# A change to a kernel

A Trainium2 kernel in Tile for eight cores. Each change is traced through the code before it is run; then its result is given, and at the end why.

## The inputs

From the reference program:

~~~python
D_MODEL = 1024
BATCH = 1
SEQ = 256
DEPTH = 2
N_META = 16
N_EVEN = (DEPTH + 1) // 2
N_ODD = DEPTH // 2
EPS = 1e-6
CONV_CH = D_MODEL // 2
CONV_WIDTH = 31
SB_HEADS = 8
SB_HEAD_DIM = 64
SB_WIDTH = SB_HEADS * SB_HEAD_DIM
Q_BLOCK = 128
EVEN_IN = 2 * CONV_CH + 3 * SB_WIDTH
EVEN_MIX = CONV_CH + SB_WIDTH
LRU_WIDTH = 1408
LRU_BLOCKS = 16
LRU_BLOCK_DIM = LRU_WIDTH // LRU_BLOCKS
LRU_CONV_WIDTH = 4
LRU_C = 8.0
D_FF = 2688
N_EXPERTS = 8
TOP_K = 2
D_FF_EXPERT = 3584
kernel_name = 'hybrid_conv_stickbreak_rglru_moe'
~~~

## The kernel

This version passes the check below. Parts that the changes do not touch are left out, as marked.

~~~python
import numpy as np
import ml_dtypes
import concourse.bass as bass
from concourse import mybir
AF = mybir.ActivationFunctionType
ALU = mybir.AluOpType
BF = mybir.dt.bfloat16
F32 = mybir.dt.float32
I32 = mybir.dt.int32
EPS = 1e-6
GROUPS = [list(range(8))]
ALL = ("core_a", "core_b", "hbm")
LNEXP = "natural_log_exp_and_others"
T = 272
NT = 34
CAP = 256
def input_shard_spec():
    return {
        "conv_w": (None, None, ALL),
        "conv_b": (None, ALL),
        "ffn_w_gate": (None, None, ALL),
        "ffn_w_up": (None, None, ALL),
        "ffn_w_down": (None, ALL, None),
# ... lines 24 to 35 left out
def _constants():
# ... lines 37 to 45 left out
    cols["iota"] = np.broadcast_to(np.arange(CAP)[None], (128, CAP)).astype(np.float32)
    cols["valid"] = ((p < NT) & ~((p < 16) & (np.arange(8)[None] == 0))).astype(np.float32)
# ... lines 48 to 50 left out
    for k, v in cols.items():
        off[k] = (o, v.shape[1])
        o += v.shape[1]
        arrays.append(v)
    return off, np.concatenate(arrays, axis=1).astype(ml_dtypes.bfloat16), np.eye(128).astype(ml_dtypes.bfloat16)
def kernel(tc, ins, outs):
    nc = tc.nc
    sy, ac, ve, po, pe = nc.sync, nc.scalar, nc.vector, nc.gpsimd, nc.tensor
    out = outs[0]
    pid = nc.partition_id()
    SYNC = mybir.DependencyInfo(mybir.DependencyClass.Sync, mybir.DependencyReason.DATA)
    off, carr, iarr = _constants()
    ctab = nc.inline_tensor(carr, name="ctab")
    itab = nc.inline_tensor(iarr, name="itab")
    def after(late, early):
        tc.add_manual_dep(late.ins, early.ins.name, SYNC, reason="pace")
    with (
        tc.sbuf_pool(name="cst", bufs=1) as cst,
        tc.sbuf_pool(name="big", bufs=1) as big,
        tc.psum_pool(name="ps", bufs=7) as psp,
        tc.psum_pool(name="pw", bufs=1) as pswarm,
        tc.manual_schedule(),
    ):
        def bank(dt=F32):
            return psp.tile([128, 512 if dt == F32 else 1024], dt, name="bank")
        MU, MD, R0 = 57344, 2 * 57344, 3 * 57344
        LAY = {
# ... lines 78 to 86 stand in the diff
                LAY[nm] = base
                base += (size + 31) // 32 * 32
            return base
        lay(R0, ("junk", 2048), ("sq", 544), ("rq", 1088), ("qh", 1088), ("zc", 1728), ("sp", 864), ("ww", 864),
# ... lines 91 to 101 stand in the diff
                if name in LAY:
                    return big.tile(shape, dt, name=name, offset=LAY[name])
                return cst.tile(shape, dt, name=name)
        act = wts = Arena()
        ident = cst.tile([128, 128], BF, name="ident")
        C = cst.tile([128, carr.shape[1]], BF, name="C")
        xt = act.tile([128, 3, 1024], BF, name="xt")
# ... lines 109 to 114 stand in the diff
        rwf = cst.tile([128, 8, 8], F32, name="rwf")
        def cc(name, rows=128, lo=0, n=None):
            o, w = off[name]
# ... lines 118 to 136 stand in the diff
                out=win[:, :, slot * 64:(slot + 1) * 64],
# ... lines 138 to 148 stand in the diff
            po.dma_start(out=vecB[r:r + n, 0:w_], in_=ins[nm][0].rearrange("(r c) -> r c", c=w_))
        po.dma_start(out=vecB[48:56, 0:88], in_=ins["lru_conv_w"][0].rearrange("j (b c) -> (j b) c", c=88))
        T_ = {}
        mgt, mut, mdt = [None] * 7, [None] * 7, [None] * 14
        def simple(nm, shape, view, src):
            def go():
                if nm not in T_:
                    T_[nm] = wts.tile(shape, BF, name=nm)
                return view(T_[nm]), src
            return go
        def gu(fc, kh, t):
            def go():
                lst, nm, o = ((mgt, "moe_w_gate", 0), (mut, "moe_w_up", MU))[t]
                if lst[fc] is None:
                    lst[fc] = big.tile([128, 8, 512], BF, name=f"{nm}{fc}", offset=o + fc * 8192)
                src = ins[nm][0, 0, kh * 512:(kh + 1) * 512, fc * 512:(fc + 1) * 512]
                return lst[fc][:, kh * 4:(kh + 1) * 4, :], src.rearrange("(k p) f -> p k f", p=128)
            return go
        def down(fp):
            def go():
                mdt[fp] = big.tile([128, 2, 1024], BF, name=f"md{fp}", offset=MD + fp * 4096)
                src = ins["moe_w_down"][0, 0, fp * 256:(fp + 1) * 256, :]
                return mdt[fp][:], src.rearrange("(f p) n -> p f n", p=128)
            return go
        wod, wid = ins["w_out_even"], ins["w_in_odd"]
        loads = []
        for h in range(2):
            for q in range(2):
                loads.append(simple("wo", [128, 8, 1024], lambda t, h=h, q=q: t[h * 64:(h + 1) * 64, q * 4:(q + 1) * 4, :],
                                    wod[0, h * 512 + q * 256:h * 512 + (q + 1) * 256, :].rearrange("(r p) n -> p r n", p=64)))
        for nm, inm in (("fg", "ffn_w_gate"), ("fu", "ffn_w_up")):
            loads.append(simple(nm, [128, 8, 336], lambda t: t[:], ins[inm][0].rearrange("(k p) f -> p k f", p=128)))
        loads.append(simple("fd", [112, 3, 1024], lambda t: t[:], ins["ffn_w_down"][0].rearrange("(k p) n -> p k n", p=112)))
        for h, base in ((1, 1408), (0, 0)):
            loads.append(simple("wio", [128, 8, 352], lambda t, h=h: t[:, :, h * 176:(h + 1) * 176],
                                wid[0, :, bass.ds(pid * 176 + base, 176)].rearrange("(k p) c -> p k c", p=128)))
        n_early = len(loads)
        loads.append(simple("woo", [88, 2, 1024], lambda t: t[:], ins["w_out_odd"][0].rearrange("(k p) n -> p k n", p=88)))
        loads.append(simple("gr", [88, 2, 88], lambda t: t[:], ins["gate_r_w"][0].rearrange("b i j -> i b j")))
        loads.append(simple("gi", [88, 2, 88], lambda t: t[:], ins["gate_i_w"][0].rearrange("b i j -> i b j")))
        loads.append(lambda: (rw[:], ins["router_w"][0].rearrange("(k p) e -> p k e", p=128)))
        loads += [gu(fc, kh, t) for fc in range(6) for kh in range(2) for t in range(2)]
        loads += [down(fp) for fp in (8, 9, 10, 11)]
        loads += [gu(6, kh, t) for kh in range(2) for t in range(2)]
        loads += [down(fp) for fp in (12, 13, 2, 3, 4, 5, 6, 7, 0, 1)]
        load_at = [0]
        def prefetch(n, dep):
            for i in range(n):
                if load_at[0] < len(loads):
                    o, src = loads[load_at[0]]()
                    load_at[0] += 1
                    d = sy.dma_start(out=o, in_=src)
                    if i == 0 and dep is not None:
                        after(d, dep)
        def exchange(dst, src, **pattern):
            shared = dict(shared_ins=[src], shared_outs=[dst]) if "reduce" in pattern else dict(shared_outs=[dst])
            with tc.collective(replica_groups=GROUPS, sems=1, **shared) as col:
                (recv,) = col.sems
                inc = col.remote_dma_broadcast_einops(dst, src, remote_sem=recv, **pattern)
                col.wait_inc(recv, inc, acquire=[dst])
# ... lines 209 to 216 stand in the diff
        c512 = cst.tile([64, 64], BF, name="c512")
        nones = cst.tile([128, 128], BF, name="nones")
# ... lines 219 to 228 stand in the diff
        junk2 = act.tile([128, 1024], BF, name="junk2")
        upad = act.tile([128, 304], BF, name="upad")
        vtok = act.tile([128, 3, 64], BF, name="vtok")
        xn = act.tile([128, 3, 1024], BF, name="xn")
        selw = act.tile([128, 528], BF, name="selw")
        sel = act.tile([128, 3, NT], BF, name="sel")
        ve.memset(ssq[:], 1.0)
        ve.memset(cd[:], 1.0 / 1024)
        ve.memset(c512[:], 1.0 / 512)
        ve.memset(nones[:], -1.0)
        ve.memset(upad[:], 0.0)
        ve.memset(vtok[:], 0.0)
        ve.memset(selw[:], 0.0)
# ... lines 242 to 256 stand in the diff
                o = i * T
                pe.transpose(b[:, o:o + 128], xn[:, 0, k * 128:(k + 1) * 128], idt())
                pe.transpose(b[:, o + 128:o + 256], xn[:, 1, k * 128:(k + 1) * 128], idt())
# ... lines 260 to 275 stand in the diff
        for k in range(8):
            pe.matmul(G2[:, 0:T], win[:, k, 128:256], xT[:, k, :], start=k == 0, stop=k == 7)
        sq = act.tile([128, T], BF, name="sq")
        ac.activation(sq[:], G1[:, 0:T], AF.Square)
        mq = bank()
        pe.matmul(mq[:, 0:T], cc("bd64"), sq[:], start=True, stop=True)
        vps = bank()
        for i, (o, n) in enumerate(((0, 128), (128, 128), (256, 16))):
            for k in range(8):
                pe.matmul(vps[0:n, i * 64:(i + 1) * 64], xT[:, k, o:o + n], win[:, k, 256:320], start=k == 0, stop=k == 7)
# ... lines 286 to 288 left out
        ve.tensor_scalar(out=sg[:], in0=G2[64:128, 0:T], scalar1=-40.0, scalar2=None, op0=ALU.max)
        ac.activation(sg[:], sg[:], AF.Exp, scale=-1.0)
        qh = act.tile([64, 2, T], BF, name="qh")
        ve.scalar_tensor_tensor(out=qh[:, 0, :], in0=G1[0:64, 0:T], scalar=gq8[:], in1=rq[0:64, :], op0=ALU.mult, op1=ALU.mult)
        ve.tensor_tensor(out=qh[:, 1, :], in0=G1[64:128, 0:T], in1=rq[64:128, :], op=ALU.mult)
        ac.activation(sg[:], sg[:], AF.Ln, bias=1.0)
        ac.activation(sg[:], sg[:], AF.Exp, scale=-1.0)
        zz = bank()
        W = 432
        pe.matmul(zz[:, 0:W], idt(), cc("mask"), start=True, stop=False, skip_group_check=True)
        pe.matmul(zz[:, 0:272], qh[:, 1, 0:128], qh[:, 0, :], start=False, stop=False, skip_group_check=True)
        pe.matmul(zz[:, 272:416], qh[:, 1, 128:256], qh[:, 0, 128:272], start=False, stop=False, skip_group_check=True)
        pe.matmul(zz[0:16, 416:432], qh[:, 1, 256:272], qh[:, 0, 256:272], start=False, stop=True, skip_group_check=True)
        zc = act.tile([128, W], F32, name="zc")
        sp = act.tile([128, W], BF, name="sp")
        ve.tensor_scalar(out=zc[:], in0=zz[:, 0:W], scalar1=40.0, scalar2=None, op0=ALU.min)
        ac.activation(zc[:], zc[:], AF.Exp)
        ac.activation(zc[:], zc[:], AF.Ln, bias=1.0)
        ve.tensor_tensor(out=upad[0:64, 30:30 + T], in0=G2[0:64, 0:T], in1=sg[:], op=ALU.mult)
        po.tensor_copy(out=upad[64:128, 29:29 + T], in_=upad[0:64, 30:30 + T])
        ve.tensor_copy(out=vtok[:, 0:2, :], in_=vps[:, 0:128].rearrange("p (s d) -> p s d", d=64))
        ve.tensor_copy(out=vtok[0:16, 2, :], in_=vps[0:16, 128:192])
        xo = bank()
        for m in range(8):
            for i, n in ((0, 128), (1, 128), (2, 16)):
# ... lines 314 to 331 stand in the diff
        pe.matmul(ops[64:128, 256:272], vtok[:, 2, :], ww[:, 416:432], start=False, stop=True, skip_group_check=True)
        vb = bank(BF)
        pe.transpose(vb[:, 0:64], vecB[:, :], idt(64, 64))
        ac.copy(mix[64:128, :], ops[64:128, 0:T])
# ... lines 336 to 341 stand in the diff
        warm(10)
        lm = bank()
        for r in range(8):
            pe.matmul(lm[0:64, 0:NT], c512[:], mixr[0:64, r, :], start=r == 0, stop=r == 7)
        warm(2)
        xc = act.tile([64, 8, NT], F32, name="xc")
        b1 = ve.tensor_tensor(out=xc[:], in0=mixr[0:64, :, :], in1=lm[0:64, 0:NT].unsqueeze(1).to_broadcast([64, 8, NT]), op=ALU.subtract)
        prefetch(3, b1)
        wo = T_["wo"]
        lsq = act.tile([64, 8, NT], BF, name="lsq")
        ac.activation(lsq[:], xc[:], AF.Square)
        lv = bank()
        for r in range(8):
            pe.matmul(lv[0:64, 0:NT], c512[:], lsq[:, r, :], start=r == 0, stop=r == 7)
        warm(6)
        ve.tensor_tensor(out=xc[:], in0=xc[:], in1=vTB[0:64, 24:32].unsqueeze(2).to_broadcast([64, 8, NT]), op=ALU.mult)
        lrs = act.tile([64, NT], F32, name="lrs")
        rsqrt_small(lrs[:], lv[0:64, 0:NT], lrs[:])
        ac.preload_act_table_set("silu_and_others")
        ve.tensor_tensor(out=xc[:], in0=xc[:], in1=lrs[:].unsqueeze(1).to_broadcast([64, 8, NT]), op=ALU.mult)
        ve.tensor_tensor(out=xc[:], in0=xc[:], in1=vTB[0:64, 32:40].unsqueeze(2).to_broadcast([64, 8, NT]), op=ALU.add)
        ac.activation(mixr[0:64, :, :], xc[:], AF.Silu)
        ac.preload_act_table_set(LNEXP)
        wps = bank()
# ... lines 366 to 369 left out
        ve.tensor_tensor(out=h1[:], in0=wps[:, 0:T].rearrange("p (m t) -> p m t", t=NT), in1=xown[:], op=ALU.add)
        def norm_stats(h, name):
            sq = act.tile([128, 8, NT], BF, name="sqn" + name)
            ac.activation(sq[:], h[:], AF.Square)
            st = bank()
            for m in range(8):
                pe.matmul(st[:, 0:NT], cd[:], sq[:, m, :], start=m == 0, stop=m == 7)
            rs = act.tile([128, NT], F32, name="rs" + name)
            rsqrt_small(rs[:], st[:, 0:NT], rs[:])
            return rs
        def norm(h, g0, name, dt=BF):
            hg = act.tile([128, 8, NT], F32, name="hg" + name)
            ve.tensor_tensor(out=hg[:], in0=h[:], in1=vTB[:, g0:g0 + 8].unsqueeze(2).to_broadcast([128, 8, NT]), op=ALU.mult)
            rs = norm_stats(h, name)
            hn = act.tile([128, 8, NT], dt, name="hn" + name)
            ve.tensor_tensor(out=hn[:], in0=hg[:], in1=rs[:].unsqueeze(1).to_broadcast([128, 8, NT]), op=ALU.mult)
            return hn
        def gather_all(hn, name):
            hall = act.tile([128, 8, 8, NT], BF, name="hall" + name)
# ... lines 389 to 405 stand in the diff
        po.memset(Pm[:], 0.0)
        fg, fu, fd = T_["fg"], T_["fu"], T_["fd"]
        hid = act.tile([112, 3, T], BF, name="hid")
        for f in range(3):
            gp, up = bank(), bank()
            for k in range(8):
                pe.matmul(gp[0:112, 0:T], fg[:, k, f * 112:(f + 1) * 112], hall1[:, :, k, :], start=k == 0, stop=k == 7)
            for k in range(8):
                pe.matmul(up[0:112, 0:T], fu[:, k, f * 112:(f + 1) * 112], hall1[:, :, k, :], start=k == 0, stop=k == 7)
            sl = act.tile([112, T], F32, name=f"sl{f}")
            b2 = ac.activation(sl[:], gp[0:112, 0:T], AF.Silu)
            if f == 0:
                prefetch(9, b2)
            ve.tensor_tensor(out=hid[:, f, :], in0=sl[:], in1=up[0:112, 0:T], op=ALU.mult)
        ac.preload_act_table_set(LNEXP)
        send1 = act.tile([128, 8, 8, NT], BF, name="send1")
        for m in range(8):
            dp = bank()
            for f in range(3):
                pe.matmul(dp[:, 0:T], fd[:, f, m * 128:(m + 1) * 128], hid[:, f, :], start=f == 0, stop=f == 2)
            srcv = dp[:, 0:T].rearrange("p (s t) -> p s t", t=NT)
            if m % 2 == 0:
                ve.tensor_copy(out=send1[:, :, m, :], in_=srcv)
            else:
                ac.copy(send1[:, :, m, :], srcv)
        warm(14)
        h2, b3 = reduce_to_owner(send1, h1, "2")
        prefetch(1, b3)
        hn2 = norm(h2, 8, "2")
        ac.preload_act_table_set("gelu_apprx_tanh_and_others")
        hall2 = gather_all(hn2, "2")
        warm(14)
        wio, woo, gr, gi = T_["wio"], T_["woo"], T_["gr"], T_["gi"]
        xpad = act.tile([88, 2, 3 + T], BF, name="xpad")
        po.memset(xpad[:], 0.0)
# ... lines 441 to 508 stand in the diff
            else:
                ac.copy(send2[:, :, m, :], srcv)
        warm(14)
        h3, b5 = reduce_to_owner(send2, h2, "3")
        prefetch(2, b5)
        hn3 = norm(h3, 16, "3", F32)
        hb3 = act.tile([128, 8, NT], BF, name="hb3")
        ac.copy(hb3[:], hn3[:])
        po.tensor_copy(out=rwf[:], in_=rw[:])
        lp = bank()
        for m in range(8):
            pe.matmul(lp[0:NT, 0:8], hn3[:, m, :], rwf[:, m, :], start=m == 0, stop=m == 7)
# ... lines 521 to 551 stand in the diff
        ve.tensor_tensor_scan(out=cin[:], data0=onz[:], data1=mk_[:], initial=0.0, op0=ALU.mult, op1=ALU.add)
        cex = act.tile([NT, 8], BF, name="cex")
        ve.tensor_tensor(out=cex[:], in0=cin[:], in1=mk_[:], op=ALU.subtract)
        pp = bank()
        pe.matmul(pp[0:NT, 0:8], cc("us", NT, 0, NT), mkb[:], start=True, stop=False)
        pe.matmul(pp[0:NT, 0:8], cc("ones34", NT, 0, NT), cex[:], start=False, stop=True)
        pt = bank()
        pe.matmul(pt[0:NT, 0:8], cc("ones34", NT, 0, NT), mkb[:], start=True, stop=True)
        pos = act.tile([NT, 8], F32, name="pos")
        ve.scalar_tensor_tensor(out=pos[:], in0=pp[0:NT, 0:8], scalar=1.0, in1=mk_[:], op0=ALU.add, op1=ALU.mult)
        ve.tensor_scalar(out=pos[:], in0=pos[:], scalar1=-1.0, scalar2=None, op0=ALU.add)
        cnt = act.tile([1, 4], F32, name="cnt")
        cni = act.tile([1, 4], I32, name="cni")
        ve.tensor_reduce(out=cnt[:, 0:1], in_=pt[0:1, 0:8], axis=mybir.AxisListType.X, op=ALU.add)
# ... lines 566 to 571 stand in the diff
        xcmp = act.tile([128, 8, CAP], BF, name="xcmp")
        po.memset(xcmp[:], 0.0)
        ytm = act.tile([128, 2, 1024], BF, name="ytm")
        def dyn(ap):
            return ap.shape_from_register(shr)
        MB = [bank() for _ in range(4)]
        for b_ in MB:
            ve.memset(b_[:, 0:CAP], 0.0)
        for m in range(8):
            gp = MB[m % 4]
            for r in range(8):
                pe.matmul(dyn(gp[:, 0:CAP]), htall[:, r, m * 128:(m + 1) * 128], dyn(Pm[:, r, :]), start=r == 0, stop=r == 7)
            if m % 2 == 0:
# ... lines 585 to 602 stand in the diff
                hidm.append(big.tile([128, 4, CAP], BF, name=f"hidm{fc}", offset=LAY["hidm0"] if fc == 0 else (fc - 1) * 8192))
            for k in range(8):
                pe.matmul(dyn(gp[:, 0:CAP]), mgt[fc][:, k, fo * 128:(fo + 1) * 128], dyn(xcmp[:, k, :]), start=k == 0, stop=k == 7)
            for k in range(8):
                pe.matmul(dyn(up[:, 0:CAP]), mut[fc][:, k, fo * 128:(fo + 1) * 128], dyn(xcmp[:, k, :]), start=k == 0, stop=k == 7)
            sl = act.tile([128, CAP], F32, name=f"sm{f % 2}")
# ... lines 609 to 615 stand in the diff
            for s in range(2):
                pe.transpose(yb[:, s * 128:(s + 1) * 128], yTs[m][:, s * 128:(s + 1) * 128], idt())
            ve.tensor_copy(out=ytm[:, :, m * 128:(m + 1) * 128], in_=yb[:, 0:256].rearrange("p (s d) -> p s d", s=2))
        def combine(m):
            op = bank()
            for s in range(2):
# ... lines 622 to 629 stand in the diff
                pe.matmul(dyn(yp[:, 0:CAP]), mdt[f // 2][:, f % 2, m * 128:(m + 1) * 128], dyn(hidm[f // 4][:, f % 4, :]), start=f == 0, stop=f == 27)
                if f == 8 and m >= 1:
                    scatter(m - 1)
                if f == 18 and m >= 1:
                    combine(m - 1)
                    if m == 4:
                        send_half(0)
            yTs[m] = act.tile([128, CAP], BF, name=f"yT{m % 2}")
# ... lines 638 to 647 stand in the diff
        otok = act.tile([NT, 1024], BF, name="otok")
        ve.tensor_copy(out=otok[:, 0:512], in_=tb[0:NT, 0:512])
        ac.copy(otok[:, 512:1024], tb[0:NT, 512:1024])
        otall = act.tile([NT, 8, 1024], BF, name="otall")
        exchange(otall[:], otok[:], repeat="R p f -> S p R f")
        sy.dma_start(out=out[0, 18:256, :].rearrange("(r j) d -> j r d", j=NT), in_=otall[:, 1:8, :])
        ac.dma_start(out=out[0, 0:18, :], in_=otall[16:34, 0, :])
~~~

## The check

Each version is built for the chip and then run in the instruction-level simulator with its race detector on. The run must end, and the outputs must be finite and agree with the reference within bounds. A version can fail by a data race, a semaphore race, a deadlock, NaN or inf, wrong values, a read of memory that it has not written, or a refusal by the build. The simulator fills memory that was never written with NaN and refuses most reads of bytes that still belong to an earlier tile. Tile gives a tile its slot at its first write; tiles of one tag take their slots in the order in which the code first writes them, while other ready work may be reordered; a deadlock over slots is found when the kernel is built.

## Change 1, to the kernel above

~~~diff
--- before.py
+++ after.py
@@ -78,9 +78,9 @@
             "wo": MD, "xt": MD + 16384, "win": MD + 22528, "xT": MD + 27648,
             "fg": MD + 32768, "fu": MD + 38144, "fd": MD + 43520, "wio": MD + 49664, "xn": MD + 49664,
             "woo": 49152, "junk2": 53248, "gg": 106496, "tr": 108672, "ti": 110848,
-            "htall": MD + 16384, "Pm": MD, "PG": MD + 4096,
-            "send3a": MU, "send3b": MU + 2176, "rs4a": MU + 4352, "rs4b": MU + 4896, "otok": MU + 5440,
-            "of": MU + 7488, "otall": MU + 8192,
+            "htall": MD + 16128, "Pm": MD, "PG": MD + 4096,
+            "send3a": MU, "send3b": MU + 2176, "rv4a": MU + 4352, "rv4b": MU + 6528, "otok": MU + 8704,
+            "of": MU + 10752, "otall": MU + 16384,
         }
         def lay(base, *items):
             for nm, size in items:
@@ -91,11 +91,13 @@
             ("upad", 608), ("mix", 544), ("vtok", 384), ("dw", 2048), ("sg", 1088), ("selw", 1056), ("sel", 204),
             ("mixr", 544), ("xown", 1088))
         lay(R0, ("xc", 1088), ("lsq", 544), ("lrs", 136))
+        for i in ("1", "2", "3"):
+            LAY["hg" + i], LAY["sqn" + i] = 55296, 56384
         for i in ("1", "2"):
             lay(R0, ("hall" + i, 4352), ("send" + i, 4352))
-        lay(R0 + 8704, ("hid", 1632), ("sl0", 1088), ("sl1", 1088), ("sl2", 1088))
-        lay(R0 + 8704, ("xpad", 1100), ("dl", 1408), ("xcv", 1088), ("aa", 2176), ("e2", 2176), ("yl", 1088))
-        lay(R0, ("htok", 2048), ("xcmp", 4096), ("GT", 1088), ("sm0", 1024), ("sm1", 1024), ("ytm", 4096), ("yT0", 512),
+        lay(R0 + 8704, ("hid", 1632), ("sl0", 1088), ("sl1", 1088), ("sl2", 1088), ("recv2", 4352))
+        lay(R0 + 8704, ("xpad", 1100), ("dl", 1408), ("xcv", 1088), ("aa", 2176), ("e2", 2176), ("yl", 1088), ("recv3", 4352))
+        lay(R0, ("htok", 2080), ("xcmp", 4096), ("GT", 1088), ("sm0", 1024), ("sm1", 1024), ("ytm", 4096), ("yT0", 512),
             ("yT1", 512), ("hidm0", 2048))
         class Arena:
             def tile(self, shape, dt, name):
@@ -109,6 +111,7 @@
         win = wts.tile([128, 8, 320], BF, name="win")
         vecA = cst.tile([32, 128], BF, name="vecA")
         vecB = cst.tile([64, 128], BF, name="vecB")
+        vTG = cst.tile([128, 8], F32, name="vTG")
         vTA = cst.tile([128, 32], F32, name="vTA")
         vTB = cst.tile([128, 64], F32, name="vTB")
         rw = cst.tile([128, 8, 8], BF, name="rw")
@@ -118,19 +121,20 @@
             return C[0:rows, o + lo:o + (w if n is None else lo + n)]
         def idt(rows=128, n=128):
             return ident[0:rows, 0:n]
-        po.memset(vecA[:], 0.0)
-        po.memset(vecB[:], 0.0)
+        vecG = cst.tile([8, 128], BF, name="vecG")
+        wrm = cst.tile([128, 512], BF, name="wrm")
+        EPSB = cst.tile([128, 1], F32, name="EPSB")
+        ve.memset(wrm[:], 0.0)
+        ve.memset(EPSB[:], EPS)
+        ve.memset(vecA[:], 0.0)
+        ve.memset(vecB[:], 0.0)
+        ac.dma_start(out=xt[:, 1, :], in_=ins["x"][0, 112:240, :])
+        sy.dma_start(out=xt[16:128, 0, :], in_=ins["x"][0, 0:112, :])
+        ac.preload_act_table_set(LNEXP)
         sy.dma_start(out=xt[0:16, 0, :], in_=ins["meta_tokens"][:, :])
-        sy.dma_start(out=xt[16:128, 0, :], in_=ins["x"][0, 0:112, :])
-        ac.dma_start(out=xt[:, 1, :], in_=ins["x"][0, 112:240, :])
         sy.dma_start(out=xt[0:16, 2, :], in_=ins["x"][0, 240:256, :])
-        ac.dma_start(out=ident[:], in_=itab[:, :])
-        po.dma_start(out=vecA[0:8, :], in_=ins["mix_norm_even"][0].rearrange("(r c) -> r c", c=128))
-        po.dma_start(out=vecA[8:23, :], in_=ins["conv_w"][0, 0:30, :].rearrange("(i j) c -> i (j c)", j=2))
-        po.dma_start(out=vecA[23:24, 0:64], in_=ins["conv_w"][0, 30:31, :])
-        po.dma_start(out=vecA[24:25, 0:64], in_=ins["conv_b"][:, :])
-        po.dma_start(out=vecA[25:26, 0:64], in_=ins["q_norm_g"][:, :])
-        po.dma_start(out=vecA[26:27, 0:64], in_=ins["k_norm_g"][:, :])
+        po.dma_start(out=ident[:], in_=itab[:, :])
+        po.dma_start(out=vecG[:], in_=ins["mix_norm_even"][0].rearrange("(r c) -> r c", c=128))
         wi = ins["w_in_even"]
         def load_win(eng, slot, base):
             eng.dma_start(
@@ -138,11 +142,16 @@
                 in_=wi[0, :, bass.ds(pid * 64 + base, 64)].rearrange("(k p) c -> p k c", p=128),
             )
         load_win(sy, 0, 1024)
-        load_win(ac, 1, 1536)
+        load_win(sy, 1, 1536)
         load_win(sy, 2, 0)
-        load_win(ac, 3, 512)
-        ac.dma_start(out=C[:], in_=ctab[:, :])
+        load_win(sy, 3, 512)
+        sy.dma_start(out=C[:], in_=ctab[:, :])
         load_win(sy, 4, 2048)
+        po.dma_start(out=vecA[0:15, :], in_=ins["conv_w"][0, 0:30, :].rearrange("(i j) c -> i (j c)", j=2))
+        po.dma_start(out=vecA[15:16, 0:64], in_=ins["conv_w"][0, 30:31, :])
+        po.dma_start(out=vecA[16:17, 0:64], in_=ins["conv_b"][:, :])
+        po.dma_start(out=vecA[17:18, 0:64], in_=ins["q_norm_g"][:, :])
+        po.dma_start(out=vecA[18:19, 0:64], in_=ins["k_norm_g"][:, :])
         for r, nm, w_, n in ((0, "ffn_norm_even", 128, 8), (8, "mix_norm_odd", 128, 8), (16, "ffn_norm_odd", 128, 8),
                              (24, "conv_ln_g", 64, 8), (32, "conv_ln_b", 64, 8), (40, "lru_conv_b", 88, 2),
                              (42, "gate_r_b", 88, 2), (44, "gate_i_b", 88, 2), (46, "lru_lambda", 88, 2)):
@@ -209,8 +218,6 @@
         def rsqrt_small(dst, src_ps, tmp):
             ac.activation(tmp, src_ps, AF.Ln, bias=EPSB[0:tmp.shape[0], :])
             ac.activation(dst, tmp, AF.Exp, scale=-0.5)
-        EPSB = cst.tile([128, 1], F32, name="EPSB")
-        wrm = cst.tile([128, 512], BF, name="wrm")
         wps_ = pswarm.tile([128, 512], F32, name="wps_")
         ones = cst.tile([128, 128], BF, name="ones")
         cd = cst.tile([128, 128], BF, name="cd")
@@ -219,10 +226,7 @@
         def warm(n):
             for _ in range(n):
                 pe.matmul(wps_[:], wrm[:, 0:128], wrm[:], start=True, stop=True, skip_group_check=True)
-        ve.memset(EPSB[:], EPS)
-        ve.memset(wrm[:], 0.0)
-        ac.preload_act_table_set(LNEXP)
-        warm(8)
+        warm(15)
         ssq = act.tile([128, 3], F32, name="ssq")
         rst = act.tile([128, 3], F32, name="rst")
         junk = act.tile([128, 1024], BF, name="junk")
@@ -242,15 +246,15 @@
         xT = act.tile([128, 8, T], BF, name="xT")
         ac.activation(junk[:], xt[:, 0, :], AF.Square, accum_out=ssq[:, 0:1])
         ve.scalar_tensor_tensor(out=junk2[:], in0=xt[:, 1, :], scalar=1.0, in1=xt[:, 1, :], op0=ALU.mult, op1=ALU.mult, accum_out=ssq[:, 1:2])
-        ac.activation(junk[0:16, :], xt[0:16, 2, :], AF.Square, accum_out=ssq[0:16, 2:3])
+        ve.scalar_tensor_tensor(out=junk2[0:16, :], in0=xt[0:16, 2, :], scalar=1.0, in1=xt[0:16, 2, :], op0=ALU.mult, op1=ALU.mult, accum_out=ssq[0:16, 2:3])
         ac.activation(rst[:], ssq[:], AF.Ln, scale=1.0 / 1024, bias=EPSB[:])
         ac.activation(rst[:], rst[:], AF.Exp, scale=-0.5)
         ve.tensor_copy(out=selw[:, 256:384], in_=ident[:])
         vb = bank(BF)
-        pe.transpose(vb[:, 0:32], vecA[:, :], idt(32, 32))
+        pe.transpose(vb[:, 0:8], vecG[:, :], idt(8, 8))
+        ve.tensor_copy(out=vTG[:], in_=vb[:, 0:8])
         for i, n in ((0, 128), (1, 128), (2, 16)):
             ve.tensor_scalar(out=xn[0:n, i, :], in0=xt[0:n, i, :], scalar1=rst[0:n, i:i + 1], scalar2=None, op0=ALU.mult)
-        ve.tensor_copy(out=vTA[:], in_=vb[:, 0:32])
         for g, ks in enumerate(((0, 1, 2), (3, 4, 5), (6, 7))):
             b = bank(BF)
             for i, k in enumerate(ks):
@@ -260,16 +264,19 @@
                 pe.transpose(b[:, o + 256:o + 272], xn[0:16, 2, k * 128:(k + 1) * 128], idt(16, 16))
             for i, k in enumerate(ks):
                 if k % 2 == 0:
-                    ac.activation(xT[:, k, :], b[:, i * T:(i + 1) * T], AF.Copy, scale=vTA[:, k:k + 1])
+                    ac.activation(xT[:, k, :], b[:, i * T:(i + 1) * T], AF.Copy, scale=vTG[:, k:k + 1])
                 else:
-                    ve.tensor_scalar(out=xT[:, k, :], in0=b[:, i * T:(i + 1) * T], scalar1=vTA[:, k:k + 1], scalar2=None, op0=ALU.mult)
+                    ve.tensor_scalar(out=xT[:, k, :], in0=b[:, i * T:(i + 1) * T], scalar1=vTG[:, k:k + 1], scalar2=None, op0=ALU.mult)
+        vb = bank(BF)
+        pe.transpose(vb[:, 0:32], vecA[:, :], idt(32, 32))
+        ve.tensor_copy(out=vTA[:], in_=vb[:, 0:32])
         dw = wts.tile([128, 16, 64], BF, name="dw")
         po.tensor_tensor(out=dw[:], in0=cc("id2").unsqueeze(1).to_broadcast([128, 16, 64]),
-                         in1=vTA[:, 8:24].unsqueeze(2).to_broadcast([128, 16, 64]), op=ALU.mult)
+                         in1=vTA[:, 0:16].unsqueeze(2).to_broadcast([128, 16, 64]), op=ALU.mult)
         for i in range(3):
             po.tensor_copy(out=sel[:, i, :], in_=selw[:, bass.ds(pid * NT + 256 - 128 * i, NT)])
         gq8 = cst.tile([64, 1], F32, name="gq8")
-        po.tensor_scalar(out=gq8[:], in0=vTA[0:64, 25:26], scalar1=vTA[0:64, 26:27], scalar2=0.125, op0=ALU.mult, op1=ALU.mult)
+        po.tensor_scalar(out=gq8[:], in0=vTA[0:64, 17:18], scalar1=vTA[0:64, 18:19], scalar2=0.125, op0=ALU.mult, op1=ALU.mult)
         G1, G2 = bank(), bank()
         for k in range(8):
             pe.matmul(G1[:, 0:T], win[:, k, 0:128], xT[:, k, :], start=k == 0, stop=k == 7)
@@ -314,18 +321,21 @@
                 pe.matmul(xo[:, m * NT:(m + 1) * NT], xt[0:n, i, m * 128:(m + 1) * 128], sel[0:n, i, :], start=i == 0, stop=i == 2)
         ve.tensor_tensor(out=sp[:], in0=zc[:], in1=zz[:, 0:W], op=ALU.max)
         cps = bank()
-        for i in range(16):
-            pe.matmul(cps[0:64, 0:T], dw[:, i, :], upad[:, 2 * i:2 * i + T], start=i == 0, stop=i == 15)
+        def conv(lo, hi):
+            for i in range(lo, hi):
+                pe.matmul(cps[0:64, 0:T], dw[:, i, :], upad[:, 2 * i:2 * i + T], start=i == 0, stop=i == 15)
+        conv(0, 6)
         pe.matmul(zz[:, 0:272], cc("nu"), sp[:, 0:272], start=False, stop=False, skip_group_check=True)
         pe.matmul(zz[:, 128:272], nones[:], sp[:, 272:416], start=False, stop=False, skip_group_check=True)
         pe.matmul(zz[:, 256:272], nones[:], sp[:, 416:432], start=False, stop=False, skip_group_check=True)
         pe.matmul(zz[:, 272:416], cc("nu"), sp[:, 272:416], start=False, stop=False, skip_group_check=True)
         pe.matmul(zz[:, 400:416], nones[:], sp[:, 416:432], start=False, stop=False, skip_group_check=True)
         pe.matmul(zz[:, 416:432], cc("nu"), sp[:, 416:432], start=False, stop=True, skip_group_check=True)
+        conv(6, 16)
         ww = act.tile([128, W], BF, name="ww")
         ac.activation(ww[:], zz[:, 0:W], AF.Exp)
         mix = act.tile([128, T], BF, name="mix")
-        ve.tensor_scalar(out=mix[0:64, :], in0=cps[0:64, 0:T], scalar1=vTA[0:64, 24:25], scalar2=None, op0=ALU.add)
+        ve.tensor_scalar(out=mix[0:64, :], in0=cps[0:64, 0:T], scalar1=vTA[0:64, 16:17], scalar2=None, op0=ALU.add)
         ops = bank()
         pe.matmul(ops[64:128, 0:T], vtok[:, 0, :], ww[:, 0:272], start=True, stop=False, skip_group_check=True)
         pe.matmul(ops[64:128, 128:272], vtok[:, 1, :], ww[:, 272:416], start=False, stop=False, skip_group_check=True)
@@ -336,6 +346,16 @@
         xown = act.tile([128, 8, NT], F32, name="xown")
         ve.tensor_copy(out=xown[:], in_=xo[:, 0:T].rearrange("p (m t) -> p m t", t=NT))
         ve.tensor_copy(out=vTB[:], in_=vb[:, 0:64])
+        lam = cst.tile([88, 8], F32, name="lam")
+        hb = cst.tile([88, 4], F32, name="hb")
+        ve.tensor_scalar(out=lam[:, 0:2], in0=vTB[0:88, 46:48], scalar1=-1.0, scalar2=None, op0=ALU.mult)
+        ve.tensor_scalar(out=lam[:, 2:4], in0=lam[:, 0:2], scalar1=40.0, scalar2=None, op0=ALU.min)
+        ac.activation(lam[:, 2:4], lam[:, 2:4], AF.Exp)
+        ac.activation(lam[:, 2:4], lam[:, 2:4], AF.Ln, bias=1.0)
+        ve.tensor_tensor(out=lam[:, 2:4], in0=lam[:, 2:4], in1=lam[:, 0:2], op=ALU.max)
+        ve.tensor_scalar(out=lam[:, 4:6], in0=lam[:, 2:4], scalar1=-4.0, scalar2=None, op0=ALU.mult)
+        ve.tensor_scalar(out=lam[:, 6:8], in0=lam[:, 2:4], scalar1=-8.0, scalar2=None, op0=ALU.mult)
+        ve.tensor_scalar(out=hb[:], in0=vTB[0:88, 42:46], scalar1=0.5, scalar2=None, op0=ALU.mult)
         mixr = act.tile([128, 8, NT], BF, name="mixr")
         prefetch(6, None)
         exchange(mixr[:], mix[:].rearrange("p (s t) -> p s t", t=NT), rearrange="R p S t -> S p R t")
@@ -389,17 +409,20 @@
             exchange(hall[:].rearrange("p r m t -> p r (m t)"), hn[:].rearrange("p m t -> p (m t)"), repeat="R p f -> S p R f")
             return hall
         def reduce_to_owner(send, h, name):
-            recv = act.tile([128, T], BF, name="rs" + name + "_")
-            exchange(recv[:], send[:].rearrange("p s m t -> p s (m t)"), reduce="R p S f -> S p f", op=ALU.add)
+            recv = act.tile([128, 8, T], BF, name="recv" + name)
+            exchange(recv[:], send[:].rearrange("p s m t -> p s (m t)"), rearrange="R p S f -> S p R f")
+            sm = bank()
+            for r in range(8):
+                pe.matmul(sm[:, 0:T], idt(), recv[:, r, :], start=r == 0, stop=r == 7)
             hn = act.tile([128, 8, NT], F32, name="h" + name)
-            ins_ = ve.tensor_tensor(out=hn[:], in0=recv[:].rearrange("p (m t) -> p m t", t=NT), in1=h[:], op=ALU.add)
+            ins_ = ve.tensor_tensor(out=hn[:], in0=sm[:, 0:T].rearrange("p (m t) -> p m t", t=NT), in1=h[:], op=ALU.add)
             return hn, ins_
         warm(4)
         hn1 = norm(h1, 0, "1")
         ac.preload_act_table_set("silu_and_others")
         hall1 = gather_all(hn1, "1")
         warm(12)
-        htall = act.tile([128, 8, 1024], BF, name="htall")
+        htall = act.tile([128, 8, 1040], BF, name="htall")
         Pm = act.tile([128, 8, CAP], BF, name="Pm")
         for r in range(8):
             po.memset(htall[:, r, :], 0.0)
@@ -441,68 +464,73 @@
         dl = wts.tile([88, 8, 88], BF, name="dl")
         for i in range(8):
             po.tensor_scalar(out=dl[:, i, :], in0=idt(88, 88), scalar1=vTB[0:88, 48 + i:49 + i], scalar2=None, op0=ALU.mult)
-        lam = cst.tile([88, 8], F32, name="lam")
-        po.tensor_scalar(out=lam[:, 0:2], in0=vTB[0:88, 46:48], scalar1=-1.0, scalar2=None, op0=ALU.mult)
-        po.tensor_scalar(out=lam[:, 2:4], in0=lam[:, 0:2], scalar1=40.0, scalar2=None, op0=ALU.min)
-        hb = cst.tile([88, 4], F32, name="hb")
-        po.tensor_scalar(out=hb[:], in0=vTB[0:88, 42:46], scalar1=0.5, scalar2=None, op0=ALU.mult)
-        for b in range(2):
+        def xproj(b):
             xp = bank()
             for k in range(8):
                 pe.matmul(xp[0:88, 0:T], wio[:, k, 176 + b * 88:264 + b * 88], hall2[:, :, k, :], start=k == 0, stop=k == 7)
             if b == 0:
                 b4 = ac.copy(xpad[:, b, 3:3 + T], xp[0:88, 0:T])
-                prefetch(8, b4)
+                prefetch(7, b4)
             else:
                 ve.tensor_copy(out=xpad[:, b, 3:3 + T], in_=xp[0:88, 0:T])
-        gps = []
-        for b in range(2):
-            g_ = bank()
-            for k in range(8):
-                pe.matmul(g_[0:88, 0:T], wio[:, k, b * 88:88 + b * 88], hall2[:, :, k, :], start=k == 0, stop=k == 7)
-            gps.append(g_)
         xcv = act.tile([88, 2, T], BF, name="xcv")
-        for b in range(2):
+        gg = act.tile([88, 2, T], F32, name="gg")
+        tr = act.tile([88, 2, T], F32, name="tr")
+        ti = act.tile([88, 2, T], F32, name="ti")
+        aa = act.tile([88, 2, T], F32, name="aa")
+        e2 = act.tile([88, 2, T], F32, name="e2")
+        def conv4(b):
             cp = bank()
             for j in range(4):
                 pe.matmul(cp[0:88, 0:T], dl[:, 2 * j + b, :], xpad[:, b, j:j + T], start=j == 0, stop=j == 3)
             ve.tensor_scalar(out=xcv[:, b, :], in0=cp[0:88, 0:T], scalar1=vTB[0:88, 40 + b:41 + b], scalar2=None, op0=ALU.add)
-        gg = act.tile([88, 2, T], F32, name="gg")
-        for b in range(2):
-            ac.activation(gg[:, b, :], gps[b][0:88, 0:T], AF.Gelu_apprx_tanh)
-        tr = act.tile([88, 2, T], F32, name="tr")
-        ti = act.tile([88, 2, T], F32, name="ti")
-        for w_, t_, o in ((gr, tr, 0), (gi, ti, 2)):
-            for b in range(2):
+        def gproj(b):
+            g_ = bank()
+            for k in range(8):
+                pe.matmul(g_[0:88, 0:T], wio[:, k, b * 88:88 + b * 88], hall2[:, :, k, :], start=k == 0, stop=k == 7)
+            return g_
+        def gates(b):
+            for w_, t_, o in ((gr, tr, 0), (gi, ti, 2)):
                 rp = bank()
                 pe.matmul(rp[0:88, 0:T], w_[:, b, :], xcv[:, b, :], start=True, stop=True)
                 ac.activation(t_[:, b, :], rp[0:88, 0:T], AF.Tanh, scale=0.5, bias=hb[:, o + b:o + b + 1])
+        xproj(0)
+        xproj(1)
+        conv4(0)
+        g0 = gproj(0)
+        gates(0)
+        ac.activation(gg[:, 0, :], g0[0:88, 0:T], AF.Gelu_apprx_tanh)
+        conv4(1)
+        g1 = gproj(1)
+        ac.activation(gg[:, 1, :], g1[0:88, 0:T], AF.Gelu_apprx_tanh)
+        gates(1)
         ac.preload_act_table_set(LNEXP)
-        ac.activation(lam[:, 2:4], lam[:, 2:4], AF.Exp)
-        ac.activation(lam[:, 2:4], lam[:, 2:4], AF.Ln, bias=1.0)
-        ve.tensor_tensor(out=lam[:, 2:4], in0=lam[:, 2:4], in1=lam[:, 0:2], op=ALU.max)
-        po.tensor_scalar(out=lam[:, 4:6], in0=lam[:, 2:4], scalar1=-4.0, scalar2=None, op0=ALU.mult)
-        po.tensor_scalar(out=lam[:, 6:8], in0=lam[:, 2:4], scalar1=-8.0, scalar2=None, op0=ALU.mult)
-        aa = act.tile([88, 2, T], F32, name="aa")
-        e2 = act.tile([88, 2, T], F32, name="e2")
         for b in range(2):
             ac.activation(e2[:, b, :], tr[:, b, :], AF.Exp, scale=lam[:, 6 + b:7 + b], bias=lam[:, 6 + b:7 + b])
-        ve.scalar_tensor_tensor(out=ti[:], in0=ti[:], scalar=1.0, in1=xcv[:], op0=ALU.add, op1=ALU.mult)
-        ve.tensor_scalar(out=e2[:], in0=e2[:], scalar1=0.99999994, scalar2=None, op0=ALU.min)
+            ve.scalar_tensor_tensor(out=ti[:, b, :], in0=ti[:, b, :], scalar=1.0, in1=xcv[:, b, :], op0=ALU.add, op1=ALU.mult)
+            ve.tensor_scalar(out=e2[:, b, :], in0=e2[:, b, :], scalar1=0.99999994, scalar2=None, op0=ALU.min)
         for b in range(2):
+            ac.activation(e2[:, b, :], e2[:, b, :], AF.Ln, scale=-1.0, bias=1.0)
+            ac.activation(e2[:, b, :], e2[:, b, :], AF.Exp, scale=0.5)
             ac.activation(aa[:, b, :], tr[:, b, :], AF.Exp, scale=lam[:, 4 + b:5 + b], bias=lam[:, 4 + b:5 + b])
-        ac.activation(e2[:], e2[:], AF.Ln, scale=-1.0, bias=1.0)
-        ac.activation(e2[:], e2[:], AF.Exp, scale=0.5)
-        ve.tensor_tensor(out=ti[:], in0=ti[:], in1=e2[:], op=ALU.mult)
         yl = act.tile([88, 2, T], BF, name="yl")
+        send2 = act.tile([128, 8, 8, NT], BF, name="send2")
+        dps = [bank() for _ in range(6)]
+        warm(10)
         for b in range(2):
+            ve.tensor_tensor(out=ti[:, b, :], in0=ti[:, b, :], in1=e2[:, b, :], op=ALU.mult)
             ve.tensor_tensor_scan(out=aa[:, b, :], data0=aa[:, b, :], data1=ti[:, b, :], initial=0.0, op0=ALU.mult, op1=ALU.add)
             ve.scalar_tensor_tensor(out=yl[:, b, :], in0=aa[:, b, :], scalar=0.5, in1=gg[:, b, :], op0=ALU.mult, op1=ALU.mult)
-        send2 = act.tile([128, 8, 8, NT], BF, name="send2")
-        for m in range(8):
-            dp = bank()
-            for b in range(2):
-                pe.matmul(dp[:, 0:T], woo[:, b, m * 128:(m + 1) * 128], yl[:, b, :], start=b == 0, stop=b == 1)
+            if b == 0:
+                for m in range(6):
+                    pe.matmul(dps[m][:, 0:T], woo[:, 0, m * 128:(m + 1) * 128], yl[:, 0, :], start=True, stop=False)
+        for m in range(8):
+            if m < 6:
+                dp = dps[m]
+            else:
+                dp = bank()
+                pe.matmul(dp[:, 0:T], woo[:, 0, m * 128:(m + 1) * 128], yl[:, 0, :], start=True, stop=False)
+            pe.matmul(dp[:, 0:T], woo[:, 1, m * 128:(m + 1) * 128], yl[:, 1, :], start=False, stop=True)
             srcv = dp[:, 0:T].rearrange("p (s t) -> p s t", t=NT)
             if m % 2 == 0:
                 ve.tensor_copy(out=send2[:, :, m, :], in_=srcv)
@@ -521,31 +549,32 @@
         tb = bank(BF)
         for m in range(8):
             pe.transpose(tb[0:NT, m * 128:(m + 1) * 128], hb3[:, m, :], idt())
-        htok = act.tile([NT, 1024], BF, name="htok")
+        htok = act.tile([NT, 1040], BF, name="htok")
+        ve.tensor_copy(out=htok[:, 1024:1040].bitcast(F32), in_=lp[0:NT, 0:8])
         ve.tensor_copy(out=htok[:, 0:512], in_=tb[0:NT, 0:512])
         ac.copy(htok[:, 512:1024], tb[0:NT, 512:1024])
         exchange(htall[0:NT, :, :], htok[:], repeat="R p f -> S p R f")
-        lg = act.tile([NT, 8], F32, name="lg")
-        ve.tensor_copy(out=lg[:], in_=lp[0:NT, 0:8])
-        mx = act.tile([NT, 8], F32, name="mx")
-        ve.max(out=mx[:], in_=lg[:])
-        nm = act.tile([NT, 4], F32, name="nm")
-        ve.tensor_scalar(out=nm[:, 0:1], in0=mx[:, 0:1], scalar1=-1.0, scalar2=None, op0=ALU.mult)
-        ex = act.tile([NT, 8], F32, name="ex")
-        ac.activation(ex[:], lg[:], AF.Exp, bias=nm[:, 0:1])
-        sel = act.tile([NT, 8], F32, name="sel")
-        ve.tensor_scalar(out=sel[:], in0=lg[:], scalar1=mx[:, 1:2], scalar2=None, op0=ALU.is_ge)
-        ve.scalar_tensor_tensor(out=ex[:], in0=ex[:], scalar=1.0, in1=sel[:], op0=ALU.mult, op1=ALU.mult, accum_out=nm[:, 1:2])
-        ve.reciprocal(nm[:, 2:3], nm[:, 1:2])
-        ve.tensor_scalar(out=ex[:], in0=ex[:], scalar1=nm[:, 2:3], scalar2=None, op0=ALU.mult)
+        lgo = act.tile([NT, 8], F32, name="lgo")
+        l2 = act.tile([NT, 8, 8], F32, name="l2")
+        m12 = act.tile([NT, 4, 8], F32, name="m12")
+        dd = act.tile([NT, 2, 8], F32, name="dd")
         ge = act.tile([128, 8], F32, name="ge")
-        exchange(ge[0:NT, :], ex[:], rearrange="R p S -> S p R")
-        ac.preload_act_table_set("silu_and_others")
-        ac.preload_act_table_set("silu_and_others")
         mk_ = act.tile([NT, 8], F32, name="mk_")
         mkb = act.tile([NT, 8], BF, name="mkb")
-        ve.scalar_tensor_tensor(out=mk_[:], in0=ge[0:NT, :], scalar=0.0, in1=cc("valid", NT), op0=ALU.is_gt, op1=ALU.mult)
+        lgv = htall[0:NT, :, 1024:1040].bitcast(F32)
+        b6 = ve.tensor_reduce(out=m12[:, 0, :], in_=lgv, axis=mybir.AxisListType.X, op=ALU.max)
+        ve.tensor_tensor(out=l2[:], in0=lgv, in1=m12[:, 0, :].unsqueeze(2).to_broadcast([NT, 8, 8]), op=ALU.is_ge)
+        ve.tensor_copy(out=lgo[:].unsqueeze(2), in_=lgv[:, :, bass.ds(pid, 1)])
+        ve.scalar_tensor_tensor(out=l2[:], in0=l2[:], scalar=-1e30, in1=lgv, op0=ALU.mult, op1=ALU.add)
+        ve.tensor_tensor(out=dd[:, 0, :], in0=lgo[:], in1=m12[:, 0, :], op=ALU.subtract)
+        ve.tensor_reduce(out=m12[:, 1, :], in_=l2[:], axis=mybir.AxisListType.X, op=ALU.max)
+        ve.tensor_tensor(out=mk_[:], in0=lgo[:], in1=m12[:, 1, :], op=ALU.is_ge)
+        ve.tensor_tensor(out=mk_[:], in0=mk_[:], in1=cc("valid", NT), op=ALU.mult)
         ve.tensor_copy(out=mkb[:], in_=mk_[:])
+        ve.tensor_tensor(out=dd[:, 1, :], in0=m12[:, 1, :], in1=m12[:, 0, :], op=ALU.subtract)
+        prefetch(len(loads) - load_at[0] - 7, b6)
+        ac.activation(dd[:], dd[:], AF.Exp)
+        ac.preload_act_table_set("silu_and_others")
         cin = act.tile([NT, 8], F32, name="cin")
         onz = act.tile([NT, 8], F32, name="onz")
         po.memset(onz[:], 1.0)
@@ -566,6 +595,9 @@
         ve.tensor_scalar(out=cni[:, 0:1], in0=cnt[:, 0:1], scalar1=2.0, scalar2=None, op0=ALU.max)
         for r in range(8):
             ve.tensor_scalar(out=Pm[0:NT, r, :], in0=cc("iota", NT), scalar1=pos[:, r:r + 1], scalar2=None, op0=ALU.is_equal)
+        ve.tensor_scalar(out=dd[:, 1, :], in0=dd[:, 1, :], scalar1=1.0, scalar2=None, op0=ALU.add)
+        ve.reciprocal(dd[:, 1, :], dd[:, 1, :])
+        ve.tensor_tensor(out=ge[0:NT, :], in0=dd[:, 0, :], in1=dd[:, 1, :], op=ALU.mult)
         nreg = pe.value_load(cni[0:1, 0:1], min_val=2, max_val=CAP)
         shr = pe.shape_register(0)
         pe.move_shape([shr], [[(1, nreg)]])
@@ -585,18 +617,21 @@
                 ve.tensor_copy(out=xcmp[:, m, :], in_=gp[:, 0:CAP])
             else:
                 ac.copy(xcmp[:, m, :], gp[:, 0:CAP])
-        PG = act.tile([NT, 8, CAP], BF, name="PG")
-        for r in range(8):
-            ve.tensor_scalar(out=PG[:, r, :], in0=Pm[0:NT, r, :], scalar1=ge[0:NT, r:r + 1], scalar2=None, op0=ALU.mult)
-        GT = act.tile([128, 2, 8, NT], BF, name="GT")
-        for s in range(2):
-            gb = bank(BF)
-            for r in range(8):
-                pe.transpose(gb[:, r * NT:(r + 1) * NT], PG[:, r, s * 128:(s + 1) * 128], idt(NT, NT))
-            ac.copy(GT[:, s, :, :], gb[:, 0:T].rearrange("p (r t) -> p r t", t=NT))
-        prefetch(100, None)
+        prefetch(5, None)
         hidm = []
+        GT = None
         for f in range(28):
+            if f == 6:
+                PG = act.tile([NT, 8, CAP], BF, name="PG")
+                for r in range(8):
+                    ve.tensor_scalar(out=PG[:, r, :], in0=Pm[0:NT, r, :], scalar1=ge[0:NT, r:r + 1], scalar2=None, op0=ALU.mult)
+                GT = act.tile([128, 2, 8, NT], BF, name="GT")
+                for s in range(2):
+                    gb = bank(BF)
+                    for r in range(8):
+                        pe.transpose(gb[:, r * NT:(r + 1) * NT], PG[:, r, s * 128:(s + 1) * 128], idt(NT, NT))
+                    ac.copy(GT[:, s, :, :], gb[:, 0:T].rearrange("p (r t) -> p r t", t=NT))
+                prefetch(100, None)
             gp, up = MB[f % 2 * 2], MB[f % 2 * 2 + 1]
             fc, fo = divmod(f, 4)
             if fo == 0:
@@ -609,7 +644,7 @@
             ac.activation(sl[:], gp[:, 0:CAP], AF.Silu)
             ve.tensor_tensor(out=hidm[fc][:, fo, :], in0=sl[:], in1=up[:, 0:CAP], op=ALU.mult)
         send3 = [act.tile([128, 8, 4, NT], BF, name="send3" + x) for x in "ab"]
-        rs4 = [act.tile([128, 4, NT], BF, name="rs4" + x) for x in "ab"]
+        rv4 = [act.tile([128, 8, 4 * NT], BF, name="rv4" + x) for x in "ab"]
         yTs = [None] * 8
         def scatter(m):
             yb = bank(BF)
@@ -622,8 +657,12 @@
                 pe.matmul(op[:, 0:T], ytm[:, s, m * 128:(m + 1) * 128], GT[:, s, :, :], start=s == 0, stop=s == 1)
             ac.copy(send3[m // 4][:, :, m % 4, :], op[:, 0:T].rearrange("p (s t) -> p s t", t=NT))
         def send_half(h):
-            exchange(rs4[h][:].rearrange("p m t -> p (m t)"), send3[h][:].rearrange("p s m t -> p s (m t)"),
-                     reduce="R p S f -> S p f", op=ALU.add)
+            exchange(rv4[h][:], send3[h][:].rearrange("p s m t -> p s (m t)"), rearrange="R p S f -> S p R f")
+        sm = bank()
+        def sum_half(h):
+            n = 4 * NT
+            for r in range(8):
+                pe.matmul(sm[:, h * n:(h + 1) * n], idt(), rv4[h][:, r, :], start=r == 0, stop=r == 7, skip_group_check=True)
         for m in range(8):
             yp = MB[m % 4]
             for f in range(28):
@@ -638,10 +677,12 @@
             ac.copy(yTs[m][:], yp[:, 0:CAP])
         scatter(7)
         combine(7)
+        sum_half(0)
         send_half(1)
+        sum_half(1)
         of = act.tile([128, 8, NT], BF, name="of")
         for h in range(2):
-            ve.tensor_tensor(out=of[:, h * 4:(h + 1) * 4, :], in0=rs4[h][:], in1=h3[:, h * 4:(h + 1) * 4, :], op=ALU.add)
+            ve.tensor_tensor(out=of[:, h * 4:(h + 1) * 4, :], in0=sm[:, h * 4 * NT:(h + 1) * 4 * NT].rearrange("p (m t) -> p m t", t=NT), in1=h3[:, h * 4:(h + 1) * 4, :], op=ALU.add)
         tb = bank(BF)
         for m in range(8):
             pe.transpose(tb[0:NT, m * 128:(m + 1) * 128], of[:, m, :], idt())
~~~

### Trace

1. Inventory of the diff.
- LAY: `htall` to MD+16128; new `rv4a/rv4b`, `otok`, `of`, `otall` offsets; `hg*`/`sqn*` at 55296/56384; `recv2`, `recv3` added; `htok` becomes 2080 B.
- Head: `vecG`/`vTG` added, `vecA` rows renumbered, constants moved up, DMA queues shuffled, `warm(15)`, third `ssq` column on `ve`.
- `conv(0, 6)`/`conv(6, 16)` surround the second group of `zz` matmuls; `lam`/`hb` are computed after `vTB`.
- `reduce_to_owner` and `send_half` become rearrange exchanges plus identity matmuls in a bank `sm`.
- RG-LRU is reordered per block, with `dps` holding six banks.
- Router logits ride in `htok[:, 1024:1040]`; top-2 is computed from `lgv`; `ge` is local.
- `PG`/`GT` move to `f == 6`; prefetch counts change.

2. Does `htall` fit? 8 × 1040 × 2 = 16640 B, so MD+16128 to MD+32768, where `fg` starts. It covers 256 B of `wo` (MD to MD+16384). `wo` is last read by the matmuls into `wps` ahead of `h1`; the `po.memset(htall...)` follows, as does `Pm` over the same tile. It also covers the last 256 B of down tile 3 (MD+12288 to MD+16384), which the old offset did not, so the load order must be counted.

3. Loads: 9 early, 4 more (13), 24 `gu` (37), `down` 8–11 (41), `gu(6)` (45), then 12, 13, 2, 3, 4, 5, 6, 7, 0, 1 (55). Prefetches 6+3+9+1+7+2 = 28. At `b6` the count is 55−28−7 = 20, covering indices 28 to 47; index 47 is tile 2 at MD+8192 to MD+12288, below `htall` and above `PG`. `prefetch(5, None)` takes 3 to 7, written after the `xcmp` matmuls that read `htall`. `prefetch(100, None)` takes 0 and 1 after the transposes that read `PG`, which itself was made from `Pm`. The seven held back are exactly the conflicting ones.

4. Do the 20 loads at `b6` hit live tiles? `gu(6)` covers 49152–57344 (`woo`, `junk2`, `hg`, `sqn`) and 106496–114688 (`gg`, `tr`, `ti`). `hg` is 1088 B to 56384 and `sqn` 544 B to 56928, inside the slot and clear of `junk2`, which ends at 55296. `hg3` is last read by `hn3`, before `b6`; `woo` and `gg` are done by `send2`. Tiles 8–13 cover `fg`, `fu`, `fd`, `wio`, all consumed. No reader comes later in the code.

5. R0: `recv2` spans 8704+1632+3264 = 13600 to 17952. Old occupants there are `mixr` (14176) and `xown` (14720), last read at `wps`/`h1`. `recv3` spans 8704+9056 = 17760 to 22112, so it meets no live tile in its own layout. `htok` 2080 = 1040 × 2. The region top grows from 17760 to 22112, by 4352 B; `hg*` and `sqn*`, 3 × 1632 = 4896 B, leave `cst` (names absent from LAY went there), and `rs2_`/`rs3_` (1088 B) disappear. New `vecG`, `vTG` and router tiles are smaller than the difference, so space does not grow.

6. MU: `send3` 2176 each, `rv4a` 4352–6528 (8 × 136 × 2 = 2176), `rv4b` to 8704, `otok` to 10752, `of` to 11296, `otall` 16384–32768. These lie over `mut` 0 to 3, last read in the 28-trip gate loop. No overlap among themselves.

7. Head operands. `pe.transpose(vb[:, 0:8], vecG[:, :], idt(8, 8))`: [8,128] to [128,8], fully written by its DMA. `vTG[:, k:k+1]`, k 0..7, serves the norm. `vecA`: 0–14 tap pairs, 15 tap 30 (upper half zero by memset), 16 bias, 17 q, 18 k; readers use 0:16, 16:17, 17:18, 18:19. All match. `ssq` column 2 rows 0–15 come from `ve` after `ve.memset(ssq[:], 1.0)`. `EPSB` and `wrm` are filled before their first readers.

8. Bank use in the head gains one tile: vb, b×3, vb, G1, G2 fill seven; mq takes the first vb, vps b0, zz b1, xo b2, cps the second vb, ops mq's slot, the last vb G1's. G1's last reads (`qh`) and G2's (`upad`) precede `ops` in the code. The open `cps` group and the `zz` writes lie in different banks, so `start` at i == 0 clears no bits of `zz`. No cycle.

9. `lam`/`hb`: `vTB` is copied just before. Exp and Ln run while LNEXP is still active. Readers use columns 4:8 of `lam` and `hb[:, o + b]`, written earlier. `conv4`, `gates` and the Gelu activations on the `gproj` banks write `xcv`, `tr`, `ti`, `gg` for each b before the Exp loop. Tanh and Gelu stay within the preloaded set; neither falls past the LNEXP switch, since `gates(1)` precedes it.

10. `dps`: could six held banks starve? All earlier tiles (`xp`, `cp`, `g_`, `rp`) have reads earlier in the code. b=0 first-writes dps 0–5; at m=0 dps[0] is finished and read; m=6 takes the seventh slot; m=7 takes dps[0]'s, freed by the m=0 copy. The copies for m 0–5 depend only on matmuls already issued. Each open group has its own bank, and `stop` comes with block 1. The sum equals the old one. No cycle.

11. `reduce_to_owner`: src [128,8,272], dst [128,8,272], pattern `R p S f -> S p R f`, the form `mixr` uses. Eight identity matmuls sum over R into fp32; `hn` reads one PSUM and one SBUF tensor, legal per the Trainium skill's PSUM page, which allows one PSUM input on VectorE. The exchange body waits `recv` with `acquire=[dst]` before the matmuls.

12. Router. `htok[:, 1024:1040].bitcast(F32)` is [34,8] at byte 2048, 4-byte aligned; the row pitch 2080 is too. Three writes cover all 1040 columns before the exchange into `htall[0:NT]`, shape [34,8,1040]. `lgv` is [34,8,8]. `m12[:,0]` is the top value; `l2` pushes it by −1e30; `m12[:,1]` is second. `lgo` copies fp32 bits of this core's expert via `bass.ds(pid, 1)`, 0..7, shape [34,8,1] on both sides. `mk_ = lgo >= second` times `valid` selects top-2. Weight exp(l−m1)/(1+exp(m2−m1)) is the normalised top-2 softmax. Unselected entries are dropped by `Pm`, whose `pos` is −1. `dd` is complete in both rows before Exp, which precedes the silu preload.

13. `ge[0:NT]` is written before `PG`. At f == 6, four slots are MB and three remain for two `gb`. `GT` is filled before `combine`, whose closure reads the rebound name. `hidm` tiles do not touch Pm or PG.

14. `sm` in the tail gets its slot at `sum_half(0)`, after `op` of `combine(7)`. Half 1's `start` clears the bank's written bits while half 0 sits in columns 0:136. Would half 0 be lost? The Trainium skill's PSUM page says only bits are cleared, not data, and half 0 gets no further matmul; it stays readable. `of` reads both halves after both groups.

15. Weighing: no fault found. The riskiest new access is the 256 B of `htall` under down tile 3; the count at `b6` that stops at tile 2, with tile 3 first in `prefetch(5, None)` after the `xcmp` matmuls, closes it. Remaining doubt lies in the builder's view of the bitcast dynamic slice and in lines left out. The forecast is a pass.

Verdict before the run: it passes the check (chance of passing: 83 in 100).

### Result

The version produced NaN or inf.

~~~text
concourse.bass_interp.WorkerFailure: Worker process crashed during simulation: 2 (exit code 1)
Worker 2 raised bass_rust.NonfiniteError: htok_1004 has 2 nan elements, 0.005656108597285068%
~~~

## Trying a fix

The message names `htok` on worker 2: 2 NaN elements are 0.005656 % of 35360 = 34 x 1040, so the tile is counted as bf16. `ve.tensor_copy(out=htok[:, 1024:1040].bitcast(F32), in_=lp[0:NT, 0:8])` is the line that sets it off. Each finite fp32 logit becomes two bf16 elements, and the one from its low half holds mantissa bits; where its exponent bits are all ones it reads as NaN. The 34 x 8 = 272 low halves make two such hits plausible. `exchange(htall[0:NT, :, :], htok[:], ...)` reads them as bf16. A repair must send the logits as real bf16 numbers without losing rank or weight precision. Three successive bf16 parts hold the 24 significant bits; two could alter near ties. No other printed line puts fp32 bits into a bf16 tile.

~~~diff
--- before.py
+++ after.py
@@ -79,5 +79,5 @@
             "fg": MD + 32768, "fu": MD + 38144, "fd": MD + 43520, "wio": MD + 49664, "xn": MD + 49664,
             "woo": 49152, "junk2": 53248, "gg": 106496, "tr": 108672, "ti": 110848,
-            "htall": MD + 16128, "Pm": MD, "PG": MD + 4096,
+            "htall": MD + 16000, "Pm": MD, "PG": MD + 4096,
             "send3a": MU, "send3b": MU + 2176, "rv4a": MU + 4352, "rv4b": MU + 6528, "otok": MU + 8704,
             "of": MU + 10752, "otall": MU + 16384,
@@ -98,5 +98,5 @@
         lay(R0 + 8704, ("hid", 1632), ("sl0", 1088), ("sl1", 1088), ("sl2", 1088), ("recv2", 4352))
         lay(R0 + 8704, ("xpad", 1100), ("dl", 1408), ("xcv", 1088), ("aa", 2176), ("e2", 2176), ("yl", 1088), ("recv3", 4352))
-        lay(R0, ("htok", 2080), ("xcmp", 4096), ("GT", 1088), ("sm0", 1024), ("sm1", 1024), ("ytm", 4096), ("yT0", 512),
+        lay(R0, ("htok", 2096), ("xcmp", 4096), ("GT", 1088), ("sm0", 1024), ("sm1", 1024), ("ytm", 4096), ("yT0", 512),
             ("yT1", 512), ("hidm0", 2048))
         class Arena:
@@ -423,5 +423,5 @@
         hall1 = gather_all(hn1, "1")
         warm(12)
-        htall = act.tile([128, 8, 1040], BF, name="htall")
+        htall = act.tile([128, 8, 1048], BF, name="htall")
         Pm = act.tile([128, 8, CAP], BF, name="Pm")
         for r in range(8):
@@ -550,6 +550,11 @@
         for m in range(8):
             pe.transpose(tb[0:NT, m * 128:(m + 1) * 128], hb3[:, m, :], idt())
-        htok = act.tile([NT, 1040], BF, name="htok")
-        ve.tensor_copy(out=htok[:, 1024:1040].bitcast(F32), in_=lp[0:NT, 0:8])
+        htok = act.tile([NT, 1048], BF, name="htok")
+        lres = act.tile([NT, 2, 8], F32, name="lres")
+        ve.tensor_copy(out=htok[:, 1024:1032], in_=lp[0:NT, 0:8])
+        ve.tensor_tensor(out=lres[:, 0, :], in0=lp[0:NT, 0:8], in1=htok[:, 1024:1032], op=ALU.subtract)
+        ve.tensor_copy(out=htok[:, 1032:1040], in_=lres[:, 0, :])
+        ve.tensor_tensor(out=lres[:, 1, :], in0=lres[:, 0, :], in1=htok[:, 1032:1040], op=ALU.subtract)
+        ve.tensor_copy(out=htok[:, 1040:1048], in_=lres[:, 1, :])
         ve.tensor_copy(out=htok[:, 0:512], in_=tb[0:NT, 0:512])
         ac.copy(htok[:, 512:1024], tb[0:NT, 512:1024])
@@ -562,8 +567,11 @@
         mk_ = act.tile([NT, 8], F32, name="mk_")
         mkb = act.tile([NT, 8], BF, name="mkb")
-        lgv = htall[0:NT, :, 1024:1040].bitcast(F32)
+        lga = act.tile([NT, 8, 8], F32, name="lga")
+        ve.tensor_tensor(out=lga[:], in0=htall[0:NT, :, 1024:1032], in1=htall[0:NT, :, 1032:1040], op=ALU.add)
+        ve.tensor_tensor(out=lga[:], in0=lga[:], in1=htall[0:NT, :, 1040:1048], op=ALU.add)
+        lgv = lga[:]
         b6 = ve.tensor_reduce(out=m12[:, 0, :], in_=lgv, axis=mybir.AxisListType.X, op=ALU.max)
         ve.tensor_tensor(out=l2[:], in0=lgv, in1=m12[:, 0, :].unsqueeze(2).to_broadcast([NT, 8, 8]), op=ALU.is_ge)
-        ve.tensor_copy(out=lgo[:].unsqueeze(2), in_=lgv[:, :, bass.ds(pid, 1)])
+        ve.tensor_copy(out=lgo[:].unsqueeze(2), in_=lga[:, :, bass.ds(pid, 1)])
         ve.scalar_tensor_tensor(out=l2[:], in0=l2[:], scalar=-1e30, in1=lgv, op0=ALU.mult, op1=ALU.add)
         ve.tensor_tensor(out=dd[:, 0, :], in0=lgo[:], in1=m12[:, 0, :], op=ALU.subtract)
~~~

Every element of `htok` is now a rounded finite number, and adding the three parts in order restores the logit, so the NaN cannot return. `htall` takes 8 x 1048 x 2 = 16768 B from MD+16000 and ends at MD+32768, where `fg` begins; it still overlaps only `wo` and down tile 3 below. `lga` and `lres` add 320 B to `cst`, less than the change freed. The remaining risk is a second fault in the router or the tail, which the failed run had not shown. Chance of passing: 77 in 100.

The patched version passed the check.

The run confirms that finite bf16 parts end the NaN and that the new layout is accepted; the patched version was not run on a chip. It removes the bf16 NaN patterns, but that only quiets the check: the fp32 bits that it replaces were the right logits. It gives up sending them directly, for seven Vector instructions in place of one and 384 B under down tile 3 instead of 256 B. The sentence of the try on exponent bits needs a limit: with all of them ones, the element reads as NaN only where its fraction is not zero, and otherwise as an infinity. "A repair must send the logits as real bf16 numbers" is too strong: an integer view of both exchange operands would move the same bytes.

## Why change 1 failed

The rule that decides, that a floating-point operand is scanned for nonfinite values in its own dtype, is not printed; the message and the passing repair bear it out. Before the change the logits stayed in the F32 tile `lg` and `htok` held only converted values. No value was wrong: only the simulator's checker objects. Source and destination dtypes are equal, so on a chip the copy does not cast.

The trace in hindsight. Step 12 went wrong. It says "Three writes cover all 1040 columns before the exchange" and checked the tail for alignment, coverage and the later F32 view. It never asked in which dtype the exchange itself reads columns 1024:1040. That the bytes were written was taken as enough; that they are finite as bf16 was assumed.

The printed code shows it: an F32 bitcast on the write, an F32 bitcast in `lgv`, and none on `exchange(htall[0:NT, :, :], htok[:], ...)`. With 272 arbitrary low halves per core on eight cores, a NaN pattern somewhere is very probable, and "NaN or inf" was among the listed failures.

Step 15 put the remaining doubt on "the builder's view of the bitcast dynamic slice". The message does not concern that slice, and the patched version slices `lga` instead, so its run does not test the bitcast form.

Step 5 listed too few old occupants of `recv2`: by the sizes in `lay`, `selw` (12896 to 13952) and `sel` (from 13952) lie there too. Their last reads, the copies into `sel` and the `xo` matmuls, come long before, so nothing failed by it.

To carry over. When a change packs fp32 data into a bf16 tile, check the dtype of every operand that touches those bytes, including the copy or exchange that only moves them: a bf16 view of an fp32 low half can be NaN and trip the simulator's nonfinite check.
